# A change to a kernel

A Trainium2 kernel in Tile. Each change is traced through the code before it is run; then its result is given, and at the end why.

## The inputs

From the reference program:

~~~python
D_MODEL = 1024
BATCH = 1
SEQ = 512
DEPTH = 2
GRID_W = 64
CTX_LEN = 256
N_BRANCH = 4
BRANCH_W = 512
RW_HEADS = 8
RW_HEAD = 64
RW_C = RW_HEADS * RW_HEAD
RW_DECAY_LORA = 64
RW_ICLR_LORA = 64
RW_GN_EPS = 64e-5
RW_SHIFT_W = 3 * RW_C + RW_DECAY_LORA + RW_ICLR_LORA
CONV_CH = 512
CONV_K = 31
CONV_LN_EPS = 1e-5
WA_HEADS = 8
WA_KV_HEADS = 2
WA_HEAD = 64
WA_GROUP = WA_HEADS // WA_KV_HEADS
WINDOW = 128
BLOCK = 128
WA_SCALE = WA_HEAD ** -0.5
MLA_HEADS = 8
MLA_Q_RANK = 256
MLA_KV_RANK = 128
MLA_NOPE = 64
MLA_ROPE = 32
MLA_V = 64
MLA_SCALE = (MLA_NOPE + MLA_ROPE) ** -0.5
ROPE_BASE = 10000.0
NORM_EPS = 1e-6
IN_SPLITS = (
    ("rw", RW_SHIFT_W),
    ("cv_glu", 2 * CONV_CH),
    ("wa_q", WA_HEADS * WA_HEAD),
    ("wa_k", WA_KV_HEADS * WA_HEAD),
    ("wa_v", WA_KV_HEADS * WA_HEAD),
    ("mla_dq", MLA_Q_RANK),
    ("mla_dkv", MLA_KV_RANK),
    ("mla_kr", MLA_ROPE),
    ("z", N_BRANCH * BRANCH_W),
    ("gate", N_BRANCH * D_MODEL),
)
~~~

The reference program's inputs, by name, type and shape:

~~~text
x: float32 [1, 512, 1024]
c: float32 [1, 1024]
ctx: float32 [1, 256, 1024]
c_ctx: float32 [1024]
norm_w: float32 [2, 1024]
ada_w: float32 [2, 1024, 3072]
ada_b: float32 [2, 3072]
w_in: float32 [2, 1024, 10016]
rwkv_mu: float32 [2, 1664]
rwkv_w0: float32 [2, 2, 512]
rwkv_w_up: float32 [2, 2, 64, 512]
rwkv_a0: float32 [2, 2, 512]
rwkv_a_up: float32 [2, 2, 64, 512]
rwkv_k_k: float32 [2, 512]
rwkv_k_a: float32 [2, 512]
rwkv_r_k: float32 [2, 8, 64]
rwkv_gn_w: float32 [2, 512]
rwkv_gn_b: float32 [2, 512]
conv_w: float32 [2, 31, 512]
conv_b: float32 [2, 512]
conv_ln_w: float32 [2, 512]
conv_ln_b: float32 [2, 512]
attn_sink: float32 [2, 8]
mla_q_norm: float32 [2, 256]
mla_q_up: float32 [2, 256, 768]
mla_kv_norm: float32 [2, 128]
mla_kv_up: float32 [2, 128, 1024]
w_branch: float32 [2, 4, 512, 1024]
w_out: float32 [2, 1024, 1024]
final_norm_w: float32 [1024]
~~~

## The kernel

This version passes the check below. Parts that the changes do not touch are left out, as marked.

~~~python
import math
from contextlib import ExitStack
import numpy as np
import concourse.bass as bass
import concourse.tile as tile
from concourse import mybir
F32 = mybir.dt.float32
F32R = mybir.dt.float32r
BF16 = mybir.dt.bfloat16
AF = mybir.ActivationFunctionType
ALU = mybir.AluOpType
AX = mybir.AxisListType
PSUM = bass.MemoryType.PSUM
DRAM = bass.MemoryType.DRAM
D = 1024
KT = 8
TC, TX = 256, 512
TT_ = TC + TX
NL = 2
SEG_C, SEG_X = (0, TC), (TC, TT_)
C0 = math.exp(-0.5)
NCH = TT_ // 64
NCC = TC // 64
GT, GC, NG = 256, 4, 3
HALVES = [32 * h + 16 * m + j for m in range(2) for h in range(2) for j in range(16)]
TILES = {}
# ... lines 27 to 29 left out
        TILES[name] = len(cols)
# ... lines 31 to 37 left out
    glu = 1664
# ... lines 39 to 51 left out
    kr = dq + 384
# ... lines 53 to 69 left out
PAR = {}
# ... lines 71 to 93 left out
    add("mask", np.tile(np.concatenate([strict, incl], 1), (2, 1)))
# ... lines 95 to 123 left out
def pack(inp):
# ... lines 125 to 163 left out
    par[:, :, o:o + n] = A["final_norm_w"].reshape(8, 128).T[None]
    out["par"] = par
# ... lines 166 to 171 stand in the diff
        self.taps = taps or {}
        self.uid = 0
        nc = self.nc
        self.cp = es.enter_context(tc.tile_pool(name="const", bufs=1))
        self.hp = es.enter_context(tc.tile_pool(name="hx", bufs=KT))
        self.wp = es.enter_context(tc.tile_pool(name="w", bufs=2))
        self.ps = es.enter_context(tc.tile_pool(name="ps", bufs=1, space=PSUM))
        self.dr = es.enter_context(tc.tile_pool(name="dr", bufs=1, space=DRAM))
        self.cst = self.cp.tile([128, NCONST], F32, name="cst")
        nc.sync.dma_start(self.cst, a["cst"])
    def n(self, s):
        self.uid += 1
        return f"{s}_{self.uid}"
# ... lines 185 to 187 left out
    def pm(self, name, i=0, n=1):
        o, _ = PAR[name]
        return self.par[:, o + i:o + i + n]
    def pd(self, n=512):
        return self.ps.tile([128, n], F32, tag="d", name=self.n("d"), bufs=2)
    def pD(self, n):
        return self.psum("D", [128, 512], 4)[:, :n]
    def psum(self, tag, shape, bufs):
        return self.pp.tile(shape, F32, tag=tag, name=self.n(tag), bufs=bufs)
    def pA(self, shape):
        return self.psum("A", shape, 3)
# ... lines 199 to 209 left out
    def split_w(self, src, n=1024, pool=None, bufs=3, raws=None):
        nc, tc = self.nc, self.tc
        pool = pool or self.wp
        out = []
        for o in range(0, n, 512):
            raw = (raws or self.wp).tile([128, 512], F32, tag="raw", name=self.n("raw"), bufs=3)
            hi = pool.tile([128, 512], F32R, tag="wh", name=self.n("wh"), bufs=bufs)
            lo = pool.tile([128, 512], F32R, tag="wl", name=self.n("wl"), bufs=bufs)
            with tc.high_priority(PRIO[self.urgent]):
                nc.sync.dma_start(raw, src[:, o:o + 512])
                nc.scalar.copy(hi, raw)
# ... lines 221 to 232 stand in the diff
            ps = (psum or self.pd)(s1 - s0)
            outs.append(ps)
# ... lines 235 to 246 stand in the diff
        ws = [self.split_w(self.a["w_in"][l, TILES[nm]], pool=pool, bufs=6, raws=pool if l else None) for nm in names]
        self.urgent = 0
        for seg in (SEG_C, SEG_X):
            for nm, w in zip(names, ws):
                psum = None if seg == SEG_X and nm != "wa" else self.pD
                self.begun[nm, (seg,)] = self.dense(w, self.hx, (seg,), psum)
# ... lines 253 to 263 left out
    def ada(self, pool, bufs, psum, l, fts, mod, par):
        nc = self.nc
        m = min(2, len(fts))
        for g in range(0, len(fts), m):
            bank = psum([128, 130 * m])
# ... lines 269 to 278 left out
            o, _ = PAR["adab"]
# ... lines 280 to 284 left out
    def ada_later(self, pool, mods):
# ... lines 286 to 288 left out
        def load(i):
            raws.append(pool.tile([128, 512], F32, tag="araw", name=self.n("ada"), bufs=ARAW))
# ... lines 291 to 323 left out
        d = self.cp.tile([128, 64], F32, tag="dpar", name=self.n("dpar"), bufs=1)
        self.dp = {}
# ... lines 326 to 347 left out
        s0, s1 = (SEG_C, SEG_X)[j]
# ... lines 349 to 374 left out
    def rwkv(self, l, rp):
        nc = self.nc
        self.last = l == NL - 1
        self.low_engine = nc.gpsimd
        both = (SEG_C, SEG_X)
        early = (("f", TX + 2, FB), ("stg", TX, STG), ("cu", TX + 30, 1), ("cacc", TX, 1))
        for tag, n, bufs in (("KB", 1024, 4), ("KR", 1024, 4), ("v2", 512, 4), ("KBt", 512, 2), ("VU", 512, 2),
                             ("X0", 256, 2), ("Xc", 128, 2), ("M", 128, 3), ("MD", 128, 2), ("o0", 256, 1),
                             ("o1", 512, 1), ("gsq", 256, 1), ("gb", 256, 1)) + (early if l else ()) + (("G", 1024, 7),):
            rp.tile([128, n], F32, tag=tag, name=self.n(tag), bufs=bufs)
        self.TM = rp.tile([128, 2 * NCH, 64], F32, tag="TM", name=self.n("TM"), bufs=1)
        right = ExitStack()
        self.rq = rq = right.enter_context(self.tc.tile_pool(name=f"q{l}", bufs=1, side="right", reuse_waits="tile"))
        for tag, n, bufs in (("wup", 512, 1), ("wul", 512, 1), ("r", GT, RB), ("tmp", GT, 4), ("kk", GT, 1),
                             ("th", GT, 1), ("kd", GT, 2), ("big", 1024, 3)):
            rq.tile([128, n], F32, tag=tag, name=self.n(tag), bufs=bufs)
        wa = self.dr.tile([2, 128, TT_], F32, name=self.n("wa"))
        self.rkv = {}
        def lora(segs):
            for ps, (s0, s1) in zip(self.proj(l, "wa", segs), segs):
                both = rp.tile([128, 2, TX], F32, tag="KB", name=self.n("wab"), bufs=4)
# ... lines 396 to 398 left out
                nc.scalar.copy(hi.bitcast(F32R), x)
                nc.vector.tensor_tensor(out=x.bitcast(F32R), in0=x, in1=hi, op=ALU.subtract)
                nc.scalar.dma_start(wa[0, 0:64, s0:s1], hi[0:64])
                nc.scalar.dma_start(wa[0, 64:128, s0:s1], x[0:64])
# ... lines 403 to 411 stand in the diff
        if not self.last:
            self.rwkv_proj(l, rp, 0, "r", both)
        else:
            self.rwkv_proj(l, rp, 0, "r", (SEG_X,))
# ... lines 416 to 461 stand in the diff
    def stage(self, rp, n):
# ... lines 463 to 469 stand in the diff
            raw = self.rq.tile([128, 256], F32, tag="tmp", name=self.n("wraw"), bufs=4)
            hi, lo = (st[w][:, x].rearrange("p d c -> p (d c)") for w in ("wup", "wul"))
            nc.sync.dma_start(raw, self.a["w_up"][l, p][:, 256 * x:256 * x + 256])
            nc.scalar.copy(hi, raw)
            nc.vector.tensor_tensor(out=lo, in0=raw, in1=hi.bitcast(F32), op=ALU.subtract)
        st["Dl"] = rp.tile([128, 2, NCH], F32, tag="Dl", name=self.n("Dl"), bufs=2)
        st["bon"] = self.dr.tile([128, TT_], F32, tag="bon", name=self.n("bon"), bufs=2)
        return st
    def rwkv_prep(self, rp, g, wa, st):
        nc = self.nc
        p = st["p"]
        s0, s1 = GT * g, GT * g + GT
        n = GT
        readout = not (self.last and g == 0)
        for x in ((0,) if g == 0 else (1, 2) if g == 1 else ()):
            st["KB"][x] = rp.tile([128, 2, GC, 2, 64], F32, tag="KB", name=self.n("KB"), bufs=4)
            st["KR"][x] = rp.tile([128, GC, 2, 2, 64], F32, tag="KR", name=self.n("KR"), bufs=4)
            st["v2"][x] = rp.tile([128, GC, 2, 64], F32, tag="v2", name=self.n("v2"), bufs=4)
        dest = (g, (0, 2, 1)[g])
        ch = lambda ap: ap.rearrange("p (c t) -> p c t", t=64)
        T = lambda nm, tag="tmp", bufs=4: self.rq.tile([128, GT], F32, tag=tag, name=self.n(nm), bufs=bufs)
        V, S, P = nc.vector, nc.scalar, nc.gpsimd
# ... lines 492 to 495 left out
        k, v, xl, r = big[:, 0], big[:, 1], big[:, 2:4], T("r", "r", RB)
# ... lines 497 to 501 left out
        def lora(ps, x, d):
            nc.tensor.matmul(ps, lhsT=st["wup"][:, x, d], rhs=xl[:, x].bitcast(F32R), start=True, stop=False)
            nc.tensor.matmul(ps, lhsT=st["wul"][:, x, d], rhs=xl[:, x].bitcast(F32R), start=False, stop=True)
        nc.gpsimd.tensor_copy(st["v2"][dest[0]][:, :, 1, :], ch(v))
        S.copy(st["v2"][dest[1]][:, :, 0, :], ch(v)[:, ::-1, ::-1])
        sq = T("sq")
# ... lines 508 to 513 stand in the diff
        V.scalar_tensor_tensor(out=kk, in0=k, scalar=col("kk", p), in1=kk, op0=ALU.mult, op1=ALU.mult)
        kds = []
        for d in range(2):
            rv = (lambda ap: ap) if d == 0 else (lambda ap: ap[:, ::-1])
            KB, KR, c0 = st["KB"][dest[d]], st["KR"][dest[d]], GC * dest[d]
# ... lines 519 to 524 stand in the diff
            S.activation(kd, th, AF.Identity, bias=dcol("ka1", p), scale=dcol("kah", p))
            nc.vector.tensor_tensor(out=kd, in0=kd, in1=k, op=ALU.mult)
            kds.append(kd)
# ... lines 528 to 533 stand in the diff
            L = T("L")
            V.tensor_tensor_scan(out=L, data0=self.c("scan"), data1=lw, initial=0.0, op0=ALU.mult, op1=ALU.add)
            E = self.rq.tile([128, GC, 65], F32, tag="E", name=self.n("E"), bufs=1)
# ... lines 537 to 546 left out
            V.tensor_tensor(out=KB[:, d, :, xk, :], in0=ch(rv(kd)), in1=ch(en), op=ALU.mult)
            V.scalar_tensor_tensor(out=KB[:, d, :, xb, :], in0=ch(rv(th)), scalar=0.5, in1=ch(en),
                                   op0=ALU.mult, op1=ALU.mult)
        if readout:
            nc.vector.tensor_tensor(out=kds[0], in0=kds[0], in1=kds[1], op=ALU.add)
# ... lines 552 to 583 stand in the diff
        Gs = st["G"]
        nb = 2 * NCH
        T = lambda nm: self.rq.tile([128, 32, 32], F32, tag="big", name=self.n(nm), bufs=3)
        AT, B, X = T("AT"), T("B"), T("X")
        P.memset(AT[:, :, nb:32], 0.0)
        for x, G in enumerate(Gs):
            for d in range(2):
                for h in range(2):
                    b = slice(64 * d + 32 * h, 64 * d + 32 * h + 32)
# ... lines 593 to 599 stand in the diff
        for t in range(31, 0, -1):
            w = 32 - t
            tv = tmp[:, :t * w].rearrange("p (s c) -> p s c", c=w)
            V.tensor_tensor(out=tv, in0=B[:, t, 0:t].unsqueeze(2).to_broadcast([128, t, w]),
                            in1=X[:, t:t + 1, t:32].to_broadcast([128, t, w]), op=ALU.mult)
# ... lines 605 to 620 stand in the diff
                    a, b = slice(64 * d, 64 * d + 32), slice(64 * d + 32, 64 * d + 64)
                    nc.tensor.matmul(ps[b, q - q0, :], lhsT=Gq[q // 4][a, q % 4, d, 32:64], rhs=TA[a, q, :],
                                     start=True, stop=True)
# ... lines 624 to 629 stand in the diff
                    a, b = slice(64 * d, 64 * d + 32), slice(64 * d + 32, 64 * d + 64)
                    nc.tensor.matmul(ps[a, q - q0, :], lhsT=Y[b, q, :], rhs=U[b, q, :], start=True, stop=True)
            pss.append((q0, q1, ps))
        for d in range(2):
            b = slice(64 * d + 32, 64 * d + 64)
            if st["p"] == 0:
                P.tensor_scalar(out=TM[b, :, 0:32], in0=U[b, 0:nb, :], scalar1=0.0, scalar2=None, op0=ALU.mult)
            for h in range(2):
                b = slice(64 * d + 32 * h, 64 * d + 32 * h + 32)
                S.copy(TM[b, :, 32 * h:32 * h + 32], U[b, 0:nb, :])
# ... lines 640 to 649 stand in the diff
        half = (slice(0, 64), slice(64, 128))
        ident = self.c("ident")
        g, cl = c // GC, c % GC
        KB, v2, G = st["KB"][g], st["v2"][g], st["G"][c // 2]
        T = lambda nm, shape, bufs=2: rp.tile(shape, F32, tag=nm, name=self.n(nm), bufs=bufs)
        psa = self.pA([128, 2, 2, 128])
        psb = self.pA([128, 2, 2, 2, 64])
        for i in range(2):
            for d in range(2):
                nc.tensor.transpose(psa[:, i, d], KB[:, d, cl + i].rearrange("p a b -> p (a b)"), ident)
        for i in range(2):
            nc.tensor.transpose(psb[:, 0, i].rearrange("p a b -> p (a b)"),
                                v2[:, cl + i].rearrange("p a b -> p (a b)"), ident)
        KBt = T("KBt", [128, 2, 2, 2, 64])
        VU = T("VU", [128, 2, 2, 2, 64])
        X0 = T("X0", [128, 2, 2, 64])
        S.copy(KBt.rearrange("p i d j n -> p (i d j n)"), psa.rearrange("p i d n -> p (i d n)"))
# ... lines 667 to 672 stand in the diff
                    h = half[1 - d]
# ... lines 674 to 685 stand in the diff
        for i in range(2):
            M = st["M"]
            Ms.append(M)
# ... lines 689 to 695 stand in the diff
                    for d in range(2):
# ... lines 697 to 748 stand in the diff
        for g in range(1 if self.last else 0, NG):
            n = GT
            s0, s1 = GT * g, GT * g + GT
            b = 0 if g == 0 else s0 - TC
            x = st["o"][min(g, 1)][:, b:b + n]
            two = g == NG - 1
            bv = rp.tile([128, n], F32, tag="X0" if two else "gb", name=self.n("bl"), bufs=2 if two else 1)
# ... lines 756 to 766 stand in the diff
            V.tensor_tensor(out=x, in0=x, in1=sq, op=ALU.mult)
            S.activation(x, x, AF.Identity, bias=self.pm("gnb", p), scale=self.pm("gnw", p))
            V.tensor_tensor(out=x, in0=x, in1=bv, op=ALU.add)
            nc.sync.dma_start(self.y[0][:, p, s0:s1], x)
    def side_units(self, l, rp):
        nc = self.nc
        V, S = nc.vector, nc.scalar
        both = (SEG_C, SEG_X)
        full = both if l < NL - 1 else (SEG_X,)
        self.sp, self.cv = {}, self.dr.tile([128, 4, TT_], F32, name=self.n("cv"))
        def store(name, t, s0, s1):
            if name not in self.sp:
# ... lines 779 to 818 stand in the diff
                nc.gpsimd.memset(u[:, 0:15], 0.0)
                nc.gpsimd.memset(u[:, 15 + n:30 + n], 0.0)
                nc.sync.dma_start(u[:, 15:15 + n], self.sp[f"u{i}"][:, s0:s1])
# ... lines 822 to 833 stand in the diff
        wide = lambda ap: ap.unsqueeze(1).to_broadcast([128, 4, CN])
        for s0 in range(TC if l == NL - 1 else 0, TT_, CN)[::-1]:
# ... lines 836 to 860 left out
    def softmax(self, ap, rows, scale, sink=None):
        nc = self.nc
        V, S = nc.vector, nc.scalar
        n = len(rows)
        st = ap.tile([128, 6, 4], F32, tag="st", name=self.n("st"), bufs=3)
        m, nm, tot, e = st[:, 0], st[:, 1], st[:, 2], st[:, 3]
# ... lines 867 to 880 left out
        for i, (_, P) in enumerate(rows):
# ... lines 882 to 890 left out
        nk, nb = P.shape[1:3]
        with self.tc.manual_schedule(engines={mybir.EngineType.PE}):
# ... lines 893 to 905 left out
    def window_inputs(self, l):
        nc = self.nc
        self.wr = ExitStack()
        self.wq = ap = self.wr.enter_context(self.tc.tile_pool(name=f"wq{l}", bufs=1, side="right", reuse_waits="tile"))
        self.rt = ap.tile([128, 2 * TX + 256], F32, tag="rope", name=self.n("rope"), bufs=1)
        nc.sync.dma_start(self.rt[:, :2 * TX], self.a["rope"][:, :2 * TX])
        nc.sync.dma_start(self.rt[:, 2 * TX:], self.a["rope"][:, 3 * TX:])
        self.ak = ap.tile([128, TT_], F32, tag="ak", name=self.n("ak"), bufs=1)
        nc.sync.dma_start(self.ak, self.sp["ak"])
        self.aq = self.window_queries(TC, TT_)
        self.av = ap.tile([128, TT_], F32, tag="av", name=self.n("av"), bufs=1)
        nc.sync.dma_start(self.av, self.sp["av"])
        wide = ap.tile([128, 2 * TT_], F32, tag="akh", name=self.n("qr"), bufs=1)
        self.partners = [self.rotated("ak")] + [self.rotated(f"q{i}", wide[:, TX * i:TX * i + TX]) for i in range(3)]
# ... lines 920 to 930 left out
    def window_rope(self):
        nc = self.nc
        rt = self.rt
        cos, sin = rt[:, 0:TX], rt[:, TX:2 * TX]
        self.mk = mk = self.wq.tile([128, 3, 128], BF16, tag="wmask", name=self.n("wmask"), bufs=1)
        nc.vector.tensor_copy(mk[:, 0:2], rt[:, 2 * TX:].rearrange("p (a b) -> p a b", a=2))
        nc.vector.tensor_copy(mk[:, 2], self.c("ident"))
        for i, x in enumerate([self.ak[:, TC:]] + [self.aq[:, j] for j in range(4)]):
            t = self.partners[i] if i < 4 else self.rotated("q3")
            nc.vector.tensor_tensor(out=t, in0=t, in1=sin, op=ALU.mult)
            nc.vector.tensor_tensor(out=x, in0=x, in1=cos, op=ALU.mult)
            nc.gpsimd.tensor_tensor(out=x, in0=x, in1=t, op=ALU.add)
            if i == 3:
                self.window_keys()
# ... lines 945 to 951 left out
    def window(self, l, ap, nxt):
        nc = self.nc
        V, S, P_ = nc.vector, nc.scalar, nc.gpsimd
        both = (SEG_C, SEG_X)
        full = both if l < NL - 1 else (SEG_X,)
        ident = self.c("ident")
        k, v, mk = self.ak, self.av, self.mk
        sk8 = self.cp.tile([128, 8], F32, tag="sk8", name=self.n("sk8"), bufs=1)
        V.tensor_scalar(out=sk8, in0=self.pm("sink", 0, 8), scalar1=8.0, scalar2=None, op0=ALU.mult)
# ... lines 961 to 972 left out
        units = 0
# ... lines 974 to 1004 left out
        for seg in full[::-1]:
# ... lines 1006 to 1009 left out
            for b in range(nb):
# ... lines 1011 to 1014 left out
                for kv in range(2):
                    P = ap.tile([128, 5, 4, 128], F32, tag="aP", name=self.n("aP"), bufs=2)[:, :nk]
# ... lines 1017 to 1030 left out
    def hilo(self, pool, src, tag, rows=128, bufs=1):
# ... lines 1032 to 1037 left out
    def mla(self, l, ap):
        nc = self.nc
        V, S, P_ = nc.vector, nc.scalar, nc.gpsimd
        both = (SEG_C, SEG_X)
        full = both if l < NL - 1 else (SEG_X,)
        ident = self.c("ident")
        rp = ap.tile([128, TX], F32, tag="rope", name=self.n("ropem"), bufs=1)
# ... lines 1045 to 1072 left out
        for s0, s1 in both:
# ... lines 1074 to 1079 left out
        wh, wl = weights(self.a["kv_up"][l][:, 512:1024], "mw")
# ... lines 1081 to 1088 left out
        kr = load("kr", TC, TT_, "mqh")
        t = ap.tile([128, TX], F32, tag="mtmp", name=self.n("mt"), bufs=1)
        V.tensor_tensor(out=t[rr], in0=kr[96:128], in1=rp[96:128], op=ALU.mult)
        V.tensor_tensor(out=kr[rr], in0=kr[rr], in1=rp[rr], op=ALU.mult)
        V.tensor_tensor(out=kr[rr], in0=kr[rr], in1=t[rr], op=ALU.add)
        S.copy(Kh[rr, TC:], kr[rr])
        V.tensor_tensor(out=Kl[rr, TC:], in0=kr[rr], in1=Kh[rr, TC:].bitcast(F32), op=ALU.subtract)
        kc = load("kr", 0, TC, "mqh")
        S.copy(Kh[rr, :TC], kc[rr])
        V.tensor_tensor(out=Kl[rr, :TC], in0=kc[rr], in1=Kh[rr, :TC].bitcast(F32), op=ALU.subtract)
# ... lines 1099 to 1107 left out
        for s0, s1 in full[::-1]:
# ... lines 1109 to 1115 left out
            for hp in range(4):
# ... lines 1117 to 1119 left out
                for hh in range(2):
# ... lines 1121 to 1150 left out
                    P = P.rearrange("p k i q -> p (k i q)")[:, :nk * n].rearrange("p (k i q) -> p k i q", i=nb, q=128)
# ... lines 1152 to 1157 left out
    def merge(self, l, mp, gp, order, nmp, nxt):
        nc = self.nc
        V, S, P_ = nc.vector, nc.scalar, nc.gpsimd
        segs = (SEG_C, SEG_X) if l < NL - 1 else (SEG_X,)
        t0, t1 = segs[0][0], segs[-1][1]
# ... lines 1163 to 1197 left out
        last = l == NL - 1
        self.low_engine = nc.vector
        op = es.enter_context(self.tc.tile_pool(name=f"o{l}", bufs=1, reuse_waits="tile"))
        if not last:
            self.pp = nmp.enter_context(self.tc.tile_pool(name=f"ps0{l + 1}", bufs=1, space=PSUM, reuse_waits="tile"))
            self.np = nmp.enter_context(self.tc.tile_pool(name=f"nm{l + 1}", bufs=1, side="right", reuse_waits="tile"))
# ... lines 1204 to 1214 left out
        V.tensor_scalar(out=g, in0=self.mod[:, 16:24, :], scalar1=0.25, scalar2=None, op0=ALU.mult)
# ... lines 1216 to 1218 left out
        steps = [(f, segs) for f in range(4)] + [(f, (h,)) for h in parts for f in range(4, 8)]
        acc = gp.tile([128, TT_], F32, tag="zt", name=self.n("sqs"), bufs=1)
        sums = {h: self.pr.tile([128, h[1] - h[0]], F32, tag=f"R{i}", name=self.n("R"), bufs=1)
                for i, h in enumerate(parts)}
        for f, sg in steps:
# ... lines 1224 to 1267 left out
    def run(self):
# ... lines 1269 to 1271 left out
        xt, held = [], ExitStack()
        xp = held.enter_context(tc.tile_pool(name="x0", bufs=1))
# ... lines 1274 to 1279 left out
        nxt = self.layer_params(0)
# ... lines 1281 to 1288 left out
        acc = xp.tile([128, TT_], F32, name="sqs")
# ... lines 1290 to 1295 left out
        for ps, (s0, s1) in zip(sums, (SEG_C, SEG_X)):
# ... lines 1297 to 1302 left out
        for l in range(NL):
# ... lines 1304 to 1310 left out
            if l == 0:
                nxt = self.layer_params(1)
            held = ExitStack()
            mp = held.enter_context(tc.tile_pool(name=f"m{l}", bufs=1, reuse_waits="tile"))
            with tc.tile_pool(name=f"g{l}", bufs=1, reuse_waits="tile") as gp:
# ... lines 1316 to 1327 left out
            if l < NL - 1:
                x1 = self.dr.tile([KT, 128, TT_], F32, name="x1")
# ... lines 1330 to 1337 left out
ARAW = 2
ASTEP = 1
# ... lines 1340 to 1346 stand in the diff
def kernel(**inputs):
    import concourse.bacc as _bacc
    from concourse.bass_utils import run_bass_kernel_spmd as _run
# ... lines 1350 to 1359 left out
~~~

## The check

Each version is built for the chip and then run in the instruction-level simulator with its race detector on. The run must end, and the outputs must be finite and agree with the reference within bounds. A version can fail by a data race, a semaphore race, a deadlock, NaN or inf, wrong values, a read of memory that it has not written, or a refusal by the build. The simulator fills memory that was never written with NaN and refuses most reads of bytes that still belong to an earlier tile. Tile gives a tile its slot at its first write; tiles of one tag take their slots in the order in which the code first writes them, while other ready work may be reordered; a deadlock over slots is found when the kernel is built. The race detector takes semaphore waits and drains, with what follows from them, as order. Queue order serves between TensorE's matmuls and transposes, except in the row-tile case below; on another engine it does not order a compute instruction's write after an earlier compute instruction's read, whatever the distance. It also counts as data races, when nothing orders them, two engines on one PSUM bank and 32-partition quadrant, reads included; two matmuls from different row tiles of one tiling mode into one bank and quadrant; and two Pool instructions in which different Q7 cores both read or both write the same 16 partitions, the cores being counted from each operand's start partition. A wait on an engine's compute instruction covers its earlier compute instructions. Most reads of SBUF or PSUM bytes last written under another tensor's name are refused, padding included.

## Change 1, to the kernel above

~~~diff
--- before.py
+++ after.py
@@ -166,6 +166,12 @@
     out["cst"] = CONST
     out["rope"] = ROPE
     return {k: np.ascontiguousarray(v) for k, v in out.items()}
+def drain(steps):
+    while True:
+        try:
+            next(steps)
+        except StopIteration as e:
+            return e.value
 class Net:
     def __init__(self, es, tc, a, out, taps=None):
         self.es, self.tc, self.nc, self.a, self.out = es, tc, tc.nc, a, out
@@ -221,12 +227,18 @@
                 self.low_engine.tensor_tensor(out=lo, in0=raw, in1=hi.bitcast(F32), op=ALU.subtract)
             out.append((hi, lo))
         return out
-    def mm3(self, ps, wh, wl, xh, xl, first, last):
+    def passes(self, ps, wh, wl, xh, xl, first, last):
         mm = self.nc.tensor.matmul
+        n = xh.shape[-1]
+        yield n
         mm(ps, lhsT=wh, rhs=xh, start=first, stop=False)
+        yield n
         mm(ps, lhsT=wh, rhs=xl, start=False, stop=False)
+        yield n
         mm(ps, lhsT=wl, rhs=xh, start=False, stop=last)
-    def dense(self, w, xs, segs, psum=None):
+    def mm3(self, *args):
+        drain(self.passes(*args))
+    def dense_steps(self, w, xs, segs, psum=None):
         outs = []
         nk = len(xs)
         for s0, s1 in segs:
@@ -235,12 +247,33 @@
             for h, (wh, wl) in enumerate(w):
                 for i in range(4):
                     k, c = 4 * h + i, slice(128 * i, 128 * i + 128)
-                    self.mm3(ps, wh[:, c], wl[:, c], xs[k][0][:, s0:s1], xs[k][1][:, s0:s1], k == 0, k == nk - 1)
+                    yield from self.passes(ps, wh[:, c], wl[:, c], xs[k][0][:, s0:s1], xs[k][1][:, s0:s1], k == 0, k == nk - 1)
         return outs
-    def proj(self, l, name, segs):
+    def dense(self, *args):
+        return drain(self.dense_steps(*args))
+    def proj_steps(self, l, name, segs):
         if (name, segs) in self.begun:
             return self.begun.pop((name, segs))
-        return self.dense(self.split_w(self.a["w_in"][l, TILES[name]]), self.hx, segs)
+        return (yield from self.dense_steps(self.split_w(self.a["w_in"][l, TILES[name]]), self.hx, segs))
+    def proj(self, *args):
+        return drain(self.proj_steps(*args))
+    def pull(self, columns):
+        self.debt += columns
+        while self.debt > 0 and self.flow:
+            n = next(self.flow[0], None)
+            if n is None:
+                self.flow.pop(0)
+            else:
+                self.debt -= n
+                self.left -= n
+        if not self.flow:
+            self.debt = 0
+    def queue(self, steps, columns, at=None):
+        self.flow.insert(len(self.flow) if at is None else at, steps)
+        self.left += columns
+    def finish(self, steps):
+        while any(x is steps for x in self.flow):
+            self.pull(512)
     def begin(self, l, pool):
         names = ("wa", "k0", "v0")
         self.urgent = BP[l]
@@ -403,9 +436,7 @@
                 nc.scalar.dma_start(wa[1, 0:64, s0:s1], x[64:128])
                 nc.scalar.dma_start(wa[1, 64:128, s0:s1], hi[64:128])
         units = self.side_units(l, rp)
-        def fill(n):
-            for _ in range(min(n, len(units))):
-                units.pop(0)()
+        self.flow, self.debt, self.left, self.last_tap = [], 0, 0, None
         for segs in ((SEG_C,), (SEG_X,)):
             lora(segs)
             self.rwkv_proj(l, rp, 0, "kv", segs)
@@ -416,46 +447,94 @@
         self.urgent = 1
         st = self.rwkv_state(l, rp, 0)
         for g in range(NG):
-            self.rwkv_prep(rp, g, wa, st)
-        self.rwkv_gram(rp, st)
-        self.rwkv_factors(st, *self.rwkv_inverse(rp, st))
+            drain(self.rwkv_prep(rp, g, wa, st))
+        st["G"] = []
+        for c in range(0, NCH, 2):
+            self.rwkv_gram(rp, st, c)
+        diag = self.rwkv_inverse(rp, st)
+        self.rwkv_factors(st, *diag)
         self.rwkv_proj(l, rp, 1)
-        fill(FILL[0])
-        for p in range(4):
-            nxt = None
-            if p < 3:
-                nxt = self.rwkv_state(l, rp, p + 1)
-                self.rwkv_prep(rp, 0, wa, nxt)
-            for c in (0, 2, 4, 6):
-                self.rwkv_chunk(rp, st, c)
-            if nxt:
-                for g in range(1, NG):
-                    self.rwkv_prep(rp, g, wa, nxt)
-            self.rwkv_chunk(rp, st, 8)
-            if nxt:
-                self.rwkv_gram(rp, nxt)
-                diag = self.rwkv_inverse(rp, nxt)
-            self.rwkv_chunk(rp, st, 10)
-            if nxt:
-                self.rwkv_factors(nxt, *diag)
-            if p == 2:
-                right.close()
-                self.window_inputs(l)
-            self.rwkv_post(rp, p, st)
-            if p == 3:
-                self.window_rope()
-            if p < 2:
-                self.rwkv_proj(l, rp, p + 2)
-            fill(FILL[p + 1])
-            st = nxt
-        fill(len(units))
-    def rwkv_proj(self, l, rp, p, names="kvr", segs=(SEG_C, SEG_X)):
+        for steps, _ in units[:FIRST]:
+            drain(steps)
+        self.conv_taps(l, rp, 0, diag[-1])
+        for unit in units[FIRST:]:
+            self.queue(*unit)
+        with self.tc.manual_schedule(engines={mybir.EngineType.PE}):
+            st["front"] = drain(self.chunk_front(rp, st, 0))
+            for p in range(4):
+                st = self.rwkv_pair(l, rp, p, st, wa, right)
+            while self.flow:
+                self.pull(512)
+    def rwkv_pair(self, l, rp, p, st, wa, right):
+        nxt = small = proj = None
+        if p < 3:
+            nxt = self.rwkv_state(l, rp, p + 1)
+            nxt["G"] = []
+            small = self.rwkv_prep(rp, 0, wa, nxt)
+        if p < 2:
+            proj = self.rwkv_proj_steps(l, rp, p + 2)
+            self.queue(proj, 24 * TT_ * 3 - (24 * TC if self.last else 0), min(1, len(self.flow)))
+        gap = max(GAP_MIN, (self.left - (3 - p) * (WAIT + SLACK)) // (42 * (3 - p) + 36))
+        for c in (0, 2, 4, 6):
+            for n, _ in enumerate(self.rwkv_chunk(rp, st, c)):
+                if small and n in (1, 3, 4):
+                    next(small, None)
+                if nxt and c == 6 and n in (1, 4):
+                    self.rwkv_gram(rp, nxt, 2 * (n // 3))
+                self.pull(gap)
+            if small and c == 2:
+                drain(small)
+                small = None
+        small = []
+        if nxt:
+            small = [self.rwkv_prep(rp, g, wa, nxt) for g in range(1, NG)]
+        for _ in self.rwkv_chunk(rp, st, 8):
+            self.pull(gap)
+            for _ in range(2):
+                while small and next(small[0], True):
+                    small.pop(0)
+                if small:
+                    self.pull(gap)
+        for steps in small:
+            drain(steps)
+        diag = None
+        if nxt:
+            for c in range(4, NCH, 2):
+                self.rwkv_gram(rp, nxt, c)
+                self.pull(GRAM_GAP)
+            diag = self.rwkv_inverse(rp, nxt)
+            self.conv_taps(l, rp, p + 1, diag[-1])
+        before = self.left
+        for _ in self.rwkv_chunk(rp, st, 10):
+            self.pull(gap)
+        if nxt:
+            nxt["front"] = drain(self.chunk_front(rp, nxt, 0))
+        for _ in self.rwkv_post(rp, p, st):
+            self.pull(POST_GAP)
+        if p == 3:
+            self.window_rope()
+        if proj:
+            self.finish(proj)
+        if nxt:
+            self.pull(max(0, WAIT - (before - self.left)))
+            self.rwkv_factors(nxt, *diag)
+            self.pull(FACTOR_GAP)
+        if p == 2:
+            for name in ("ak", "av", "q0", "q1", "q2", "q3"):
+                assert name in self.sp, name
+            right.close()
+            self.window_inputs(l)
+        return nxt
+    def rwkv_proj(self, *args):
+        drain(self.rwkv_proj_steps(*args))
+    def rwkv_proj_steps(self, l, rp, p, names="kvr", segs=(SEG_C, SEG_X)):
         nc = self.nc
         for nm in names:
             sg = (SEG_X,) if self.last and nm == "r" else segs
             if (nm, p) not in self.rkv:
                 self.rkv[nm, p] = self.dr.tile([128, TT_], F32, tag=f"{nm}mix", name=self.n(f"{nm}mix"), bufs=4)
-            for ps, (s0, s1) in zip(self.proj(l, f"{nm}{p}", sg), sg):
+            pss = yield from self.proj_steps(l, f"{nm}{p}", sg)
+            for ps, (s0, s1) in zip(pss, sg):
                 t = self.stage(rp, s1 - s0)
                 self.shift_mix(rp, ps, 4 * "rkv".index(nm) + p, t)
                 nc.sync.dma_start(self.rkv[nm, p][:, s0:s1], t)
@@ -463,7 +542,7 @@
         return rp.tile([128, TX], F32, tag="stg", name=self.n("stg"), bufs=STG)[:, :n]
     def rwkv_state(self, l, rp, p):
         nc = self.nc
-        st = {"p": p, "KB": {}, "KR": {}, "v2": {}, "M": None, "o": {}, "c": None}
+        st = {"p": p, "KB": {}, "KR": {}, "v2": {}, "M": None, "o": {}}
         st["wup"] = self.rq.tile([128, 2, 2, 128], F32R, tag="wup", name=self.n("wup"), bufs=1)
         st["wul"] = self.rq.tile([128, 2, 2, 128], F32R, tag="wul", name=self.n("wul"), bufs=1)
         for x in range(2):
@@ -508,6 +587,7 @@
         S.activation(sq, k, AF.Square, scale=col("kk", p))
         ps = self.pE([128, n])
         nc.tensor.matmul(ps, lhsT=self.c("blk"), rhs=sq, start=True, stop=True)
+        yield
         kk = T("kk", "kk", 1)
         V.tensor_scalar(out=kk, in0=ps, scalar1=1e-24, scalar2=None, op0=ALU.max)
         V.reciprocal(kk, kk)
@@ -519,6 +599,7 @@
             dc = 4 * d + p
             ps = self.pE([128, n])
             lora(ps, 1, d)
+            yield
             th = T("th", "th", 1)
             S.activation(th, ps, AF.Tanh, bias=dcol("a0h", dc), scale=0.5)
             kd = T("kd", "kd", 2)
@@ -528,6 +609,7 @@
             V.scalar_tensor_tensor(out=th, in0=th, scalar=1.0, in1=kk, op0=ALU.add, op1=ALU.mult)
             ps = self.pE([128, n])
             lora(ps, 0, d)
+            yield
             lw = T("lw")
             S.activation(rv(lw), ps, AF.Tanh, bias=dcol("w0h", dc), scale=0.5)
             V.tensor_scalar(out=lw, in0=lw, scalar1=-0.5 * C0, scalar2=-0.5 * C0, op0=ALU.mult, op1=ALU.add)
@@ -552,32 +634,31 @@
             V.scalar_tensor_tensor(out=kds[0], in0=r, scalar=col("rk", p), in1=kds[0], op0=ALU.mult, op1=ALU.mult)
             ps = self.pE([128, n])
             nc.tensor.matmul(ps, lhsT=self.c("blk"), rhs=kds[0], start=True, stop=True)
+            yield
             bv = T("bv")
             V.tensor_tensor(out=bv, in0=v, in1=ps, op=ALU.mult)
             nc.sync.dma_start(st["bon"][:, s0:s1], bv)
-    def rwkv_gram(self, rp, st):
+    def rwkv_gram(self, rp, st, c):
         nc = self.nc
         mask = self.c("mask")
-        st["G"] = []
-        for c in range(0, NCH, 2):
-            x, cl = c // GC, c % GC
-            KB, KR = st["KB"][x], st["KR"][x]
-            w = 64 if (self.last and x == 0) else 128
-            G = rp.tile([128, 2, 2, 2, 128], F32, tag="G", name=self.n("G"), bufs=NCH // 2 + 1)
-            st["G"].append(G)
-            pss = [self.pA([128, 2, 2, 128]) for j in range(2)]
-            for i in range(2):
-                for d in range(2):
-                    for j in range(2):
-                        rows = slice(64 * j, 64 * j + 64)
-                        nc.tensor.matmul(pss[j][:, i, d, :w],
-                                         lhsT=KB[rows, d, cl + i].rearrange("p a b -> p (a b)"),
-                                         rhs=KR[rows, cl + i, 0:w // 64, d, :],
-                                         start=True, stop=True)
-            for j, ps in enumerate(pss):
-                nc.vector.tensor_tensor(out=G[:, j, :, :, :w].rearrange("p i d w -> p (i d) w"),
-                                        in0=ps[:, :, :, :w].rearrange("p i d w -> p (i d) w"),
-                                        in1=mask[:, :w].unsqueeze(1).to_broadcast([128, 4, w]), op=ALU.mult)
+        x, cl = c // GC, c % GC
+        KB, KR = st["KB"][x], st["KR"][x]
+        w = 64 if (self.last and x == 0) else 128
+        G = rp.tile([128, 2, 2, 2, 128], F32, tag="G", name=self.n("G"), bufs=NCH // 2 + 1)
+        st["G"].append(G)
+        pss = [self.pA([128, 2, 2, 128]) for j in range(2)]
+        for i in range(2):
+            for d in range(2):
+                for j in range(2):
+                    rows = slice(64 * j, 64 * j + 64)
+                    nc.tensor.matmul(pss[j][:, i, d, :w],
+                                     lhsT=KB[rows, d, cl + i].rearrange("p a b -> p (a b)"),
+                                     rhs=KR[rows, cl + i, 0:w // 64, d, :],
+                                     start=True, stop=True)
+        for j, ps in enumerate(pss):
+            nc.vector.tensor_tensor(out=G[:, j, :, :, :w].rearrange("p i d w -> p (i d) w"),
+                                    in0=ps[:, :, :, :w].rearrange("p i d w -> p (i d) w"),
+                                    in1=mask[:, :w].unsqueeze(1).to_broadcast([128, 4, w]), op=ALU.mult)
     def rwkv_inverse(self, rp, st):
         nc = self.nc
         V, S, P = nc.vector, nc.scalar, nc.gpsimd
@@ -593,7 +674,10 @@
                     S.copy(AT[b, :, 4 * x:4 * x + 4].rearrange("p t q -> p q t"),
                            G.rearrange("p j i d t -> p (j i) d t")[b, :, d, 32 * h:32 * h + 32])
         flat = lambda t: t.rearrange("p a b -> p (a b)")
-        V.transpose(out=flat(B), in_=flat(AT))
+        first = V.transpose(out=flat(B), in_=flat(AT))
+        if self.last_tap is not None:
+            self.tc.add_manual_dep(first.ins, self.last_tap.name, mybir.DependencyInfo(
+                mybir.DependencyClass.NoSync, mybir.DependencyReason.DATA), reason="taps")
         P.memset(X, 0.0)
         P.memset(flat(X)[:, ::33], 1.0)
         tmp = self.rq.tile([128, 256], F32, tag="Xt", name=self.n("Xt"), bufs=1)
@@ -605,16 +689,16 @@
             V.tensor_tensor(out=X[:, 0:t, t:32], in0=X[:, 0:t, t:32], in1=tv, op=ALU.subtract)
         U, TA = T("U"), T("TA")
         V.transpose(out=TA.rearrange("p q s -> p s q"), in_=X)
-        V.transpose(out=U.rearrange("p q t -> p t q"), in_=X.rearrange("p s t -> p t s"))
-        return U, TA
-    def rwkv_factors(self, st, U, TA):
+        last = V.transpose(out=U.rearrange("p q t -> p t q"), in_=X.rearrange("p s t -> p t s"))
+        return U, TA, last.ins
+    def rwkv_factors(self, st, U, TA, _):
         nc = self.nc
         S, P = nc.scalar, nc.gpsimd
         TM, nb = self.TM, 2 * NCH
         Y = self.rq.tile([128, 32, 32], F32, tag="big", name=self.n("Y"), bufs=3)
         Gq = [G.rearrange("p j i d t -> p (j i) d t") for G in st["G"]]
-        pss = []
-        for q0, q1 in ((0, 16), (16, 24)):
+        ranges = ((0, 16), (16, 24))
+        for q0, q1 in ranges:
             ps = self.pA([128, q1 - q0, 32])
             for q in range(q0, q1):
                 for d in range(2):
@@ -624,6 +708,9 @@
             for d in range(2):
                 b = slice(64 * d + 32, 64 * d + 64)
                 S.copy(Y[b, q0:q1, :], ps[b])
+        self.pull(FACTOR_GAP)
+        pss = []
+        for q0, q1 in ranges:
             ps = self.pA([128, q1 - q0, 32])
             for q in range(q0, q1):
                 for d in range(2):
@@ -640,10 +727,6 @@
             a = slice(64 * d, 64 * d + 32)
             for q0, q1, ps in pss:
                 S.mul(TM[a, q0:q1, 32:64], ps[a], -1.0)
-    def rwkv_chunk(self, rp, st, c):
-        cur = st["c"] or self.chunk_front(rp, st, c)
-        st["c"] = self.chunk_front(rp, st, c + 2) if c + 2 < NCH else None
-        self.chunk_back(rp, st, c, *cur)
     def chunk_front(self, rp, st, c):
         nc = self.nc
         V, S, mm = nc.vector, nc.scalar, nc.tensor.matmul
@@ -667,6 +750,7 @@
         for d in range(2):
             h = half[1 - d]
             V.tensor_copy(VU[h, d], psb[h, 0])
+        yield
         for i in range(2):
             for j in range(2):
                 for d in range(2):
@@ -674,12 +758,13 @@
                     mm(psb[half[d], 1, i, j], lhsT=G[h, j, i, d, 0:64], rhs=VU[h, d, i, j], start=True, stop=True)
         S.mul(X0, psb[:, 1], -1.0)
         return KBt, VU, X0
-    def chunk_back(self, rp, st, c, KBt, VU, X0):
-        nc, tc = self.nc, self.tc
+    def rwkv_chunk(self, rp, st, c):
+        nc = self.nc
         V, S, P, mm = nc.vector, nc.scalar, nc.gpsimd, nc.tensor.matmul
         half = (slice(0, 64), slice(64, 128))
         g, cl = c // GC, c % GC
         KR, G, TM, Dl = st["KR"][g], st["G"][c // 2], self.TM, st["Dl"]
+        KBt, VU, X0 = st["front"]
         T = lambda nm, shape, bufs=2: rp.tile(shape, F32, tag=nm, name=self.n(nm), bufs=bufs)
         read = not (self.last and g == 0)
         Ms = []
@@ -689,7 +774,8 @@
             D = Dl[:, :, c + i:c + i + 1]
             bank = self.pB([128, 2, 512])
             z = bank[:, :, 0:64]
-            u, q = (bank[:, x, 64:192].rearrange("p (a b) -> p a b", a=2) for x in range(2))
+            u = [bank[half[d], d, 64:192].rearrange("p (a b) -> p a b", a=2) for d in range(2)]
+            q = bank[:, 1, 192:320].rearrange("p (a b) -> p a b", a=2)
             X = X0[:, i]
             if M is not None:
                 for j in range(2):
@@ -697,52 +783,60 @@
                         mm(z[half[d], j], lhsT=KR[half[j], cl + i, 0, d, :], rhs=M[half[j], d], start=True, stop=True)
                 X = T("Xc", [128, 2, 64])
                 V.tensor_tensor(out=X, in0=X0[:, i], in1=z, op=ALU.subtract)
+                yield
             for j in range(2):
                 for d in range(2):
                     h = half[d]
-                    mm(u[h, j], lhsT=TM[h, 2 * c + 2 * j + i, :], rhs=X[h, j], start=True, stop=True)
-            S.copy(VU[half[0], 0, i], u[half[0]])
-            V.tensor_copy(VU[half[1], 1, i], u[half[1]])
-            if c + i == NCH - 1:
-                break
-            for d in range(2):
-                for j in range(2):
-                    mm(q[half[j], d], lhsT=KBt[:, i, d, j], rhs=VU[:, d, i, j], start=True, stop=True)
-            st["M"] = M2 = T("M", [128, 2, 64], 3)
-            if M is None:
-                V.tensor_tensor(out=M2, in0=q, in1=D.to_broadcast([128, 2, 64]), op=ALU.mult)
-                continue
-            MD = T("MD", [128, 2, 64])
-            nc.gpsimd.tensor_tensor(out=MD, in0=M, in1=D.to_broadcast([128, 2, 64]), op=ALU.mult)
-            for d in range(2):
-                V.scalar_tensor_tensor(out=M2[:, d], in0=q[:, d], scalar=D[:, d], in1=MD[:, d],
-                                       op0=ALU.mult, op1=ALU.add)
-        if not read:
-            return
-        po = self.pA([128, 2, 2, 64])
-        with tc.manual_schedule(engines={mybir.EngineType.PE}):
+                    mm(u[d][:, j], lhsT=TM[h, 2 * c + 2 * j + i, :], rhs=X[h, j], start=True, stop=True)
+            S.copy(VU[half[0], 0, i], u[0])
+            V.tensor_copy(VU[half[1], 1, i], u[1])
+            if i == 0 and c + 2 < NCH:
+                front = self.chunk_front(rp, st, c + 2)
+                next(front)
+            elif c + 2 < NCH:
+                st["front"] = drain(front)
+            yield
+            if c + i < NCH - 1:
+                for d in range(2):
+                    for j in range(2):
+                        mm(q[half[j], d], lhsT=KBt[:, i, d, j], rhs=VU[:, d, i, j], start=True, stop=True)
+                st["M"] = M2 = T("M", [128, 2, 64], 3)
+                if M is None:
+                    V.tensor_tensor(out=M2, in0=q, in1=D.to_broadcast([128, 2, 64]), op=ALU.mult)
+                else:
+                    MD = T("MD", [128, 2, 64])
+                    nc.gpsimd.tensor_tensor(out=MD, in0=M, in1=D.to_broadcast([128, 2, 64]), op=ALU.mult)
+                    for d in range(2):
+                        V.scalar_tensor_tensor(out=M2[:, d], in0=q[:, d], scalar=D[:, d], in1=MD[:, d],
+                                               op0=ALU.mult, op1=ALU.add)
+            if i == 0:
+                yield
+        if read:
+            po = self.pA([128, 2, 2, 64])
             for i in range(2):
-                m0 = Ms[i]
                 for d in range(2):
                     for j in range(2):
                         mm(po[half[j], d, i], lhsT=VU[:, d, i, j], rhs=G[:, j, i, d, 64:128],
-                           start=True, stop=m0 is None)
-                    if m0 is not None:
-                        for j in range(2):
-                            mm(po[half[j], d, i], lhsT=m0[half[j], d], rhs=KR[half[j], cl + i, 1, d, :],
+                           start=(i, d) == (0, 0), stop=Ms[i] is None)
+            for i in range(2):
+                for d in range(2):
+                    for j in range(2):
+                        if Ms[i] is not None:
+                            mm(po[half[j], d, i], lhsT=Ms[i][half[j], d], rhs=KR[half[j], cl + i, 1, d, :],
                                start=False, stop=True)
-        sg, e0, e1 = (0, 0, NCC) if g == 0 else (1, NCC, NCH)
-        if c == e0:
-            st["o"][sg] = rp.tile([128, 64 * (e1 - e0)], F32, tag=f"o{sg}", name=self.n("o"), bufs=1)
-        o = st["o"][sg]
-        for d in range(2):
-            t0 = 64 * (c - e0 if d == 0 else e1 - 2 - c)
-            dst = o[:, t0:t0 + 128] if d == 0 else o[:, t0:t0 + 128][:, ::-1]
-            dst = dst.rearrange("p (i t) -> p i t", t=64)
-            if c < (e0 + e1) // 2:
-                S.copy(dst, po[:, d])
-            else:
-                V.tensor_tensor(out=dst, in0=dst, in1=po[:, d], op=ALU.add)
+            sg, e0, e1 = (0, 0, NCC) if g == 0 else (1, NCC, NCH)
+            if c == e0:
+                st["o"][sg] = rp.tile([128, 64 * (e1 - e0)], F32, tag=f"o{sg}", name=self.n("o"), bufs=1)
+            o = st["o"][sg]
+            for d in range(2):
+                t0 = 64 * (c - e0 if d == 0 else e1 - 2 - c)
+                dst = o[:, t0:t0 + 128] if d == 0 else o[:, t0:t0 + 128][:, ::-1]
+                dst = dst.rearrange("p (i t) -> p i t", t=64)
+                if c < (e0 + e1) // 2:
+                    S.copy(dst, po[:, d])
+                else:
+                    V.tensor_tensor(out=dst, in0=dst, in1=po[:, d], op=ALU.add)
+        yield
     def rwkv_post(self, rp, p, st):
         nc = self.nc
         V, S = nc.vector, nc.scalar
@@ -756,11 +850,13 @@
             nc.sync.dma_start(bv, st["bon"][:, s0:s1])
             ps = self.pE([128, n])
             nc.tensor.matmul(ps, lhsT=self.c("blk"), rhs=x, start=True, stop=True)
+            yield
             V.scalar_tensor_tensor(out=x, in0=ps, scalar=-1.0 / 64, in1=x, op0=ALU.mult, op1=ALU.add)
             sq = rp.tile([128, n], F32, tag="X0" if two else "gsq", name=self.n("gsq"), bufs=2 if two else 1)
             S.activation(sq, x, AF.Square)
             ps = self.pE([128, n])
             nc.tensor.matmul(ps, lhsT=self.c("blk"), rhs=sq, start=True, stop=True)
+            yield
             V.tensor_scalar(out=sq, in0=ps, scalar1=1.0 / 64, scalar2=64e-5, op0=ALU.mult, op1=ALU.add)
             S.activation(sq, sq, AF.Sqrt)
             V.reciprocal(sq, sq)
@@ -779,40 +875,46 @@
                 self.sp[name] = self.dr.tile([128, TT_], F32, tag="sp" + name, name=self.n("sp" + name), bufs=1)
             nc.sync.dma_start(self.sp[name][:, s0:s1], t)
         def plain(name, segs):
-            for ps, (s0, s1) in zip(self.proj(l, name, segs), segs):
+            pss = yield from self.proj_steps(l, name, segs)
+            for ps, (s0, s1) in zip(pss, segs):
                 t = self.stage(rp, s1 - s0)
                 S.copy(t, ps)
                 store(name, t, s0, s1)
         def glu(i):
             ts = []
-            for ps, (s0, s1) in zip(self.proj(l, f"gb{i}", full), full):
+            pss = yield from self.proj_steps(l, f"gb{i}", full)
+            for ps, (s0, s1) in zip(pss, full):
                 ts.append(self.stage(rp, s1 - s0))
                 S.activation(ts[-1], ps, AF.Tanh, scale=0.5)
-            for t, ps, (s0, s1) in zip(ts, self.proj(l, f"ga{i}", full), full):
+            pss = yield from self.proj_steps(l, f"ga{i}", full)
+            for t, ps, (s0, s1) in zip(ts, pss, full):
                 V.scalar_tensor_tensor(out=t, in0=t, scalar=1.0, in1=ps, op0=ALU.add, op1=ALU.mult)
                 store(f"u{i}", t, s0, s1)
-            self.conv_taps(l, rp, i)
         def gate(b, i):
-            for ps, (s0, s1) in zip(self.proj(l, f"z{b}{i}", full), full):
+            pss = yield from self.proj_steps(l, f"z{b}{i}", full)
+            for ps, (s0, s1) in zip(pss, full):
                 t = self.stage(rp, s1 - s0)
                 S.activation(t, ps, AF.Tanh, scale=0.5)
                 V.scalar_tensor_tensor(out=t, in0=t, scalar=1.0, in1=ps, op0=ALU.add, op1=ALU.mult)
                 store(f"z{b}{i}", t, s0, s1)
         def mix(b, f):
-            for ps, (s0, s1) in zip(self.proj(l, f"g{b}{f}", full), full):
+            pss = yield from self.proj_steps(l, f"g{b}{f}", full)
+            for ps, (s0, s1) in zip(pss, full):
                 t = self.stage(rp, s1 - s0)
                 S.activation(t, ps, AF.Tanh, scale=0.5)
                 store(f"g{b}{f}", t, s0, s1)
-        units = [lambda i=i: glu(i) for i in range(4)]
-        units += [lambda a=a: plain(*a) for a in (("ak", both), ("av", both), ("q0", full), ("q1", full), ("q2", full),
-                                                  ("q3", full), ("dkv", both), ("kr", both), ("dq0", full), ("dq1", full))]
-        units += [lambda b=b, i=i: gate(b, i) for b in range(4) for i in range(4)]
-        units += [lambda f=f: mix(*f) for f in AHEAD[l]]
+        one = lambda segs: 24 * sum(s1 - s0 for s0, s1 in segs)
+        units = [(glu(i), 2 * one(full)) for i in range(4)]
+        units += [(plain(nm, segs), one(segs)) for nm, segs in (
+            ("ak", both), ("av", both), ("q0", full), ("q1", full), ("q2", full),
+            ("q3", full), ("dkv", both), ("kr", both), ("dq0", full), ("dq1", full))]
+        units += [(gate(b, i), one(full)) for b in range(4) for i in range(4)]
+        units += [(mix(*f), one(full)) for f in AHEAD[l]]
         return units
-    def conv_taps(self, l, rp, i):
+    def conv_taps(self, l, rp, i, after):
         nc, tc = self.nc, self.tc
         V, S = nc.vector, nc.scalar
-        with tc.high_priority(-1000000):
+        with tc.high_priority(-1000000), tc.issue_after(after):
             for s0, s1 in (SEG_C, SEG_X) if l < NL - 1 else (SEG_X,):
                 n = s1 - s0
                 u = rp.tile([128, TX + 30], F32, tag="cu", name=self.n("cu"), bufs=1)
@@ -822,12 +924,16 @@
                 acc = rp.tile([128, TX], F32, tag="cacc", name=self.n("cacc"), bufs=1)[:, :n]
                 for k in range(31):
                     w = self.pm("cw", 31 * i + k)
-                    if k == 0:
-                        V.tensor_scalar(out=acc, in0=u[:, 0:n], scalar1=w, scalar2=self.dp["cb2"][:, i:i + 1],
-                                        op0=ALU.mult, op1=ALU.add)
-                    else:
-                        V.scalar_tensor_tensor(out=acc, in0=u[:, k:n + k], scalar=w, in1=acc, op0=ALU.mult, op1=ALU.add)
+                    for x0 in range(0, n, TC):
+                        x1 = x0 + TC
+                        if k == 0:
+                            V.tensor_scalar(out=acc[:, x0:x1], in0=u[:, x0:x1], scalar1=w, scalar2=self.dp["cb2"][:, i:i + 1],
+                                            op0=ALU.mult, op1=ALU.add)
+                        else:
+                            t = V.scalar_tensor_tensor(out=acc[:, x0:x1], in0=u[:, x0 + k:x1 + k], scalar=w,
+                                                       in1=acc[:, x0:x1], op0=ALU.mult, op1=ALU.add)
                 nc.sync.dma_start(self.cv[:, i, s0:s1], acc)
+        self.last_tap = t.ins
     def conv_norm(self, l, cp):
         nc = self.nc
         V, S, P_ = nc.vector, nc.scalar, nc.gpsimd
@@ -1340,7 +1446,10 @@
 PRIO = (0, 1000000)
 FB, STG = 2, 2
 RB = 1
-FILL = (3, 3, 5, 7, 10)
+FIRST = 3
+GAP_MIN = 1536
+WAIT, SLACK = 72000, 9000
+GRAM_GAP, POST_GAP, FACTOR_GAP = 1024, 3072, 2048
 AHEAD = tuple([(2, 7 - i) for i in range(n)] for n in (3, 8))
 WA_SCALE = 64 ** -0.5
 MLA_SCALE = 96 ** -0.5
~~~

### Trace

1. The hunks, in order.
- `drain` runs a generator to its end.
- `mm3`, `dense` and `proj` become generators (`passes`, `dense_steps`, `proj_steps`) with draining wrappers.
- `pull`, `queue` and `finish` spend column counts on `self.flow`.
- The main loop moves into `rwkv_pair`, under `manual_schedule(engines={PE})`. The front of the next pair's chunk 0 is now issued before `rwkv_post`.
- `rwkv_prep` and `rwkv_post` gain yields. `rwkv_gram` takes one `c` (tag G, 7 slots; PSUM tag A, 3 slots).
- `rwkv_inverse` adds a manual edge and returns its last instruction. `rwkv_factors` runs in two phases.
- `chunk_front` is split by a yield. `rwkv_chunk` takes over `chunk_back`: `u` and `q` are at new places of the B banks, and the start flags on `po` change.
- `side_units` returns generators with column counts. `conv_taps` is split by 256 columns under `issue_after`.
- The constants change.

2. B banks. `bank[128, 2, 512]` in F32 is two 2 KiB banks. `z` is columns 0:64 of both. `u[0]` is partitions 0-63 of bank 0, columns 64:192; `u[1]` is partitions 64-127 of bank 1, columns 64:192. `q` is bank 1, columns 192:320. Could the row tiles meet? The `u` matmul of d=0 has K rows 0-63 and outputs on partitions 0-63 of bank 0; that of d=1 has rows 64-127 and outputs on 64-127 of bank 1. Bank and quadrants both differ. The `z` matmuls put row tile `j` into bank `j`. The copies take `u[0]` as [64, 2, 64] into `VU[half[0], 0, i]`, which has the same shape. `q` needs both halves of `VU`, so it follows both copies. Nothing here accumulates, so the cleared bits of a finished region do no harm.

3. `po` is [128, 2, 2, 64], 256 fp32 columns, one bank. Does `start=(i, d) == (0, 0)` lose a sum? For i=0, d=0 the two matmuls j=0 and j=1 each clear their own pair of quadrants. The next six find clear bits at their columns and overwrite, which the Trainium skill's PSUM page gives for a matmul without `first_mm`. The second loop comes after all eight and adds where the bits are set. At c=0, i=0 `Ms[0]` is None and that region stays at its first product. The values are right.

4. PSUM tag A across yields. `next(front)` writes psa and psb; psb stays live until `drain(front)` at i=1. At c=6, n=1, `rwkv_gram` takes two A tiles: psb plus two is three, once psa is released by `S.copy(KBt...)`. KBt has two slots: chunk c holds one, and chunk c-2 is finished. The masked products release the gram pair afterwards. `po` at the end of the chunk comes after psb is read by `S.mul(X0, ...)`. This closes without a cycle.

5. Tag G, seven slots. During chunk 6 the next state's gram 0 takes the seventh slot. Gram 2 takes the slot of G[0], last read in chunk 0. Grams 4 to 10 reuse G[1] to G[4], whose chunks 2 to 8 are done by then. That count holds.

6. Queue contents. `units[:FIRST]` drains glu 0, 1 and 2, so u0 to u2 exist for `conv_taps` 0 to 2. glu 3 is first in `flow`, with `proj` inserted at index 1 behind it. `finish(proj)` in pair 0 can therefore only end once glu 3 is exhausted, before `conv_taps(3)` in pair 2. The name `u3` has its writer.

7. Moved front: which tiles does it hold? After chunk 10 of pair 0: `nxt["front"] = drain(self.chunk_front(rp, nxt, 0))`. It writes KBt, VU and X0 for the next pair. Their readers are in the next pair's chunk 0: `KBt, VU, X0 = st["front"]`, then `X = X0[:, i]` as `rhs=X[h, j]` of the `u` matmul for i=0, and `in0=X0[:, i]` for i=1. So this X0 tile stays live through everything up to the next `rwkv_pair`.

8. Who else uses tag X0? The reservation is `("X0", 256, 2)`: two slots. `rwkv_post` at its last group has `two = g == NG - 1`, true at g=2, and then `bv = rp.tile(... tag="X0" if two else "gb" ...)` and `sq = rp.tile(... tag="X0" if two else "gsq" ... bufs=2 ...)`. It needs two X0 slots of the same pool `rp`.

9. Slots for pair 0. Chunk 8's X0 is in slot a and chunk 10's in slot b. The next front's X0 takes a after chunk 8. Chunk 10 frees b. In `rwkv_post`, g=0 (absent in the last layer) and g=1 use gb and gsq. At g=2 the DMA from `st["bon"]` writes bv, which takes b. Then `S.activation(sq, x, AF.Square)` is sq's first write and needs a slot.

10. Can either slot be freed? Slot b: bv is last read by `V.tensor_tensor(out=x, in0=x, in1=bv, op=ALU.add)`, which acts on the x already multiplied by sq, so it depends on sq. Slot a: it waits for the `u` matmuls and the X subtraction of the next pair's chunk 0. Could the scheduler bring those forward? The `u` matmuls are TensorE work inside `with self.tc.manual_schedule(engines={mybir.EngineType.PE})`, which keeps TensorE in code order. The code has `nc.tensor.matmul(ps, lhsT=self.c("blk"), rhs=sq, ...)` of this same post ahead of them, and that matmul reads sq. The cycle: sq's slot -> chunk 0's matmul -> the post's matmul on sq -> sq's first write. No third slot exists.

11. Was this absent before? The old code called `chunk_front(rp, st, c)` for chunk 0 inside the next pair, after `rwkv_post`, and at c=10 set `st["c"]` to None. No X0 tile was live in the post, so two slots sufficed there. The move alone creates the third live tile.

12. Remaining places. KBt and VU are not used by the post, so their two slots hold. The `conv_taps` split reads `u[:, x0 + k:x1 + k]`, at most index 512+30 for n=512, inside TX+30; the accumulations per half cover 0:n. The last TM write in factors comes after chunk 10 and after the front, and the front does not read TM. No illegal operand is visible. How `rp` is opened is in lines left out, but the slot count is given in the tile calls themselves.

13. Weighing. The numeric and PSUM changes of steps 2 to 4 close. The X0 tag needs three live tiles in two slots in `rwkv_post` at g=2 of pair 0, already in layer 0, on every schedule that keeps TensorE's code order. Slot deadlocks are found when the kernel is built, so this is met ahead of any simulated value or race. The forecast is a deadlock.

Verdict before the run: it deadlocks (chance of passing: 4 in 100).

### Result

The version deadlocked.

~~~text
DeadlockException: Deadlock detected!
Tile dpar_2898_16627 (needed by I-16628, InstTensorScalarPtr from kernel.py::364) is waiting for a slot of tag 'dpar' of pool 'const' (bufs=1); all of that tag's slots are held by dpar_94_496.
Tile sk8_4247_23848 (needed by I-23849, InstTensorScalarPtr from kernel.py::1066) is waiting for a slot of tag 'sk8' of pool 'const' (bufs=1); all of that tag's slots are held by sk8_1512_8966.
Tile f_792_4523 (needed by I-4524, InstMemset from kernel.py::402) is waiting for a slot of tag 'f' of pool 'p10' (bufs=2); all of that tag's slots are held by f_760_4322, f_762_4330.
Tile E_773_4372 (needed by I-4373, InstMemset from kernel.py::619) is waiting for a slot of tag 'E' of pool 'q0' (bufs=1); all of that tag's slots are held by E_750_4267.
Tile r_849_4810 (needed by I-4813, InstDMACopy from kernel.py::579) is waiting for a slot of tag 'r' of pool 'q0' (bufs=1); all of that tag's slots are held by r_715_4100.
Tile wh_678_3828 (needed by I-3831, InstTensorCopy from kernel.py::226) is waiting for a slot of tag 'wh' of pool 'w' (bufs=3); all of that tag's slots are held by wh_662_3741, wh_665_3747, wh_675_3822.
Tile gsq_668_3760 (needed by I-3761, InstActivation from kernel.py::856) is waiting for a slot of tag 'X0' of pool 'p10' (bufs=2); all of that tag's slots are held by X0_646_3653, bl_656_3726.
Tile raw_724_4134 (needed by I-4137, InstDMACopy from kernel.py::225) is waiting for a slot of tag 'raw' of pool 'w' (bufs=3); all of that tag's slots are held by raw_677_3827, raw_685_3890, raw_688_3896.
Tile bl_984_5666 (needed by I-5667, InstDMACopy from kernel.py::850) is waiting for a slot of tag 'gb' of pool 'p10' (bufs=1); all of that tag's slots are held by bl_979_5629.
Tile cu_954_5420 (needed by I-5421, InstMemset from kernel.py::921) is waiting for a slot of tag 'cu' of pool 'p10' (bufs=1); all of that tag's slots are held by cu_952_5383.
[cut]
~~~

## Trying a fix

Steps 7 to 10 found it: `gsq_668` waits for tag `X0` of pool `p10`, bufs=2, held by `X0_646` (the moved front's tile) and `bl_656` (the post's `bv`). The last post group has to leave `X0` and use the reserved `gb` and `gsq`.

~~~diff
--- before.py
+++ after.py
@@ -846,6 +846,5 @@
             b = 0 if g == 0 else s0 - TC
             x = st["o"][min(g, 1)][:, b:b + n]
-            two = g == NG - 1
-            bv = rp.tile([128, n], F32, tag="X0" if two else "gb", name=self.n("bl"), bufs=2 if two else 1)
+            bv = rp.tile([128, n], F32, tag="gb", name=self.n("bl"), bufs=1)
             nc.sync.dma_start(bv, st["bon"][:, s0:s1])
             ps = self.pE([128, n])
@@ -853,5 +852,5 @@
             yield
             V.scalar_tensor_tensor(out=x, in0=ps, scalar=-1.0 / 64, in1=x, op0=ALU.mult, op1=ALU.add)
-            sq = rp.tile([128, n], F32, tag="X0" if two else "gsq", name=self.n("gsq"), bufs=2 if two else 1)
+            sq = rp.tile([128, n], F32, tag="gsq", name=self.n("gsq"), bufs=1)
             S.activation(sq, x, AF.Square)
             ps = self.pE([128, n])
~~~

The last group now waits only for the preceding group's reads of `gb` and `gsq`, whose matmuls come earlier in TensorE order, so the cycle is cut. Both tags already hold 256 columns, so no space is added, and the column counts pulled from the flow stay the same. A second fault hidden by the deadlock, such as a race in the interleaved work, remains the chief risk; a pass is likelier than not. Chance of passing: 77 in 100.

The patched version stopped with an error in the simulator.

~~~text
RuntimeError: I-2312: start=False matmul into A_417_2309 outside an open accumulation group in that PSUM bank (none started, already stopped, or the data belongs to another group): missing start=True?
~~~

### A second try, on top of the first

The build now ends, so the slot cycle is gone; a second fault that it hid shows. `A_417_2309` fits `po` of chunk 0. Counting from 2309, 2310 and 2311 fit its two matmuls at `(i, d) == (0, 0)`, and I-2312 the first at `(0, 1)`. There `Ms[0]` is None, so the pair has `start=True` and `stop=True`: the group is closed, yet I-2312 has `start=False`. Step 3 followed the bits and left out `stop`. Later chunks repeat the slip: the second loop stops at every region. A start at every region inside the change's two loops would clear the bits of products still awaiting their sum. Each region therefore has to start, add and stop before the next, as in the version that passed; the rest of the interleaving stays.

~~~diff
--- before.py
+++ after.py
@@ -818,9 +818,7 @@
                     for j in range(2):
                         mm(po[half[j], d, i], lhsT=VU[:, d, i, j], rhs=G[:, j, i, d, 64:128],
-                           start=(i, d) == (0, 0), stop=Ms[i] is None)
-            for i in range(2):
-                for d in range(2):
-                    for j in range(2):
-                        if Ms[i] is not None:
+                           start=True, stop=Ms[i] is None)
+                    if Ms[i] is not None:
+                        for j in range(2):
                             mm(po[half[j], d, i], lhsT=Ms[i][half[j], d], rhs=KR[half[j], cl + i, 1, d, :],
                                start=False, stop=True)
~~~

Each region of `po` now opens its own group, adds the state product where there is one, and closes before the next start clears the bits. The j halves lie in different quadrants, so neither start harms the other. No tile is added, and TensorE keeps the matmuls inside the same stretch of code. The run stopped early, so a later race or refusal in the interleaved work may still be hidden; a pass is likelier than not. Chance of passing: 80 in 100.

The patched version passed the check.

The run confirms that the two edits together pass the check; it was not run on a chip. The first edit removes the slot cycle. The second only quiets the check: by the written-bits the sums on `po` were right already, and it meets the simulator's rule on groups. Given up are a second buffer for the last post group and the change's two-loop order on `po`. "has to leave `X0`" overstates: a third slot would also break the cycle, its space untested. "Each region therefore has to start" does too: the regions' columns are disjoint, so one start in each pair of quadrants can serve the sums. For the check the group could then stay open until its last product there.

## Why change 1 failed

The deciding rule is that a tile keeps its slot until its readers are done. The check's text says that a deadlock over slots is found when the kernel is built; it does not say how long a slot is kept, but the holders listed agree with this. The other waits in the list are likely downstream. In the passing kernel above, `chunk_front` for chunk 0 ran after the post, which protected the same two-slot lines.

The second fault has its rule in the simulator's message: for matmuls written as these of `po` are, one with `start=False` needs an accumulation group that is open in its PSUM bank and quadrants, and `stop=True` closes it there. Before the change, each region of `po` opened and closed its own group. On trn2 the Trainium skill's PSUM page gives the stop flag no observable effect, and lets later products at disjoint columns overwrite after one start. By that page the refused flags would still give right sums; only the simulator objects to them.

On a chip. The build stops while the instructions are being ordered, so no program exists and nothing reaches a chip.

The trace in hindsight. Steps 7 to 10 decided the build's deadlock and hold. Step 10 took the meaning of `manual_schedule` on PE from its name, since no printed line defines it; the reported deadlock agrees.

Step 3 followed the written-bits and did not examine the `stop` flags. Its sums agree with the PSUM page, but step 13's claim that the changes of steps 2 to 4 close fails in the check: the simulator refused the `po` flags once the build ended. Step 2's reason that `q` follows both copies does not hold for d=0: those matmuls read `VU[:, 0]`, which the copy of `u[1]` does not write, yet the one with j=1 writes the bank and quadrants that this copy reads. What orders them is that Tile serializes two engines' accesses to one bank of a tile. The patched version keeps the B bank layout, the gram slots and the taps of steps 2, 4, 5, 6 and 12, so those closures hold in the check. It replaces the `po` start flags and the order of the two loops, so the passing run does not test those as change 1 wrote them.

To carry over. When a change moves a producer ahead of a block, count the live tiles per tag across that block, including tiles that borrow the tag under a condition such as `"X0" if two else "gsq"`. Then ask whether any order, such as a fixed TensorE order, keeps the early tile's readers behind the block. When start flags change, follow the stop flags as well: the check may refuse a group whose sums are right.
